# A change to a kernel

A Trainium2 kernel in Tile. Each change is traced through the code before it is run; then its result is given, and at the end why.

## The inputs

From the reference program:

~~~python
D_MODEL = 1024
BATCH = 1
SEQ = 256
DEPTH = 2
DEC_BATCH = 1
DEC_SEQ = 512
PAST_LEN = 128
N_META = 16
BLOCK = 128
WINDOW = 128
ROPE_THETA = 500000.0
MLA_HEADS = D_MODEL // 64
MLA_NOPE = 64
MLA_ROPE = 32
MLA_V = 64
MLA_KV_RANK = 4 * MLA_NOPE
MLA_Q_RANK = 3 * MLA_KV_RANK
GQA_Q_HEADS = 16
GQA_KV_HEADS = 4
GQA_GROUP = GQA_Q_HEADS // GQA_KV_HEADS
GQA_HEAD_DIM = D_MODEL // GQA_Q_HEADS
GQA_ROT = GQA_HEAD_DIM // 4
D_FF = 4 * D_MODEL
N_MLA_LAYERS = (DEPTH + 1) // 2
N_GQA_LAYERS = DEPTH // 2
DN_ALPHA = (2.0 * DEPTH) ** 0.25
DN_BETA = (8.0 * DEPTH) ** -0.25
LN_EPS = 1e-5
RMS_EPS = 1e-6
NEG_INF = -1e30
kernel_name = 'hybrid_mla_swa_sink_encoder'
_drawn_inputs = setup_inputs
def setup_inputs(seed: int = 0) -> dict:
    key = jax.random.key(seed)
    ks = jax.random.split(key, 20)
    def nrm(k, shape, scale):
        return jax.random.normal(k, shape, jnp.float32) * scale
    d = D_MODEL
    a, g = N_MLA_LAYERS, N_GQA_LAYERS
    qkv_out = (GQA_Q_HEADS + 2 * GQA_KV_HEADS) * GQA_HEAD_DIM
    return {
        'x_prompt': nrm(ks[0], (BATCH, SEQ, d), 1.0),
        'x_sample': nrm(ks[1], (DEC_BATCH, DEC_SEQ, d), 1.0),
        'meta_tokens': nrm(ks[2], (N_META, d), 1.0),
        'mla_w_in': nrm(ks[3], (a, d, MLA_Q_RANK + MLA_KV_RANK + MLA_ROPE), d ** -0.5),
        'mla_g_q': 1.0 + nrm(ks[4], (a, MLA_Q_RANK), 0.02),
        'mla_w_uq': nrm(ks[5], (a, MLA_Q_RANK, MLA_HEADS * (MLA_NOPE + MLA_ROPE)), MLA_Q_RANK ** -0.5),
        'mla_g_kv': 1.0 + nrm(ks[6], (a, MLA_KV_RANK), 0.02),
        'mla_w_ukv': nrm(ks[7], (a, MLA_KV_RANK, MLA_HEADS * (MLA_NOPE + MLA_V)), MLA_KV_RANK ** -0.5),
        'mla_w_o': nrm(ks[8], (a, MLA_HEADS * MLA_V, d), DN_BETA * (MLA_HEADS * MLA_V) ** -0.5),
        'gqa_w_qkv': nrm(ks[9], (g, d, qkv_out), d ** -0.5),
        'gqa_sink': nrm(ks[10], (g, GQA_Q_HEADS), 0.5),
        'gqa_w_o': nrm(ks[11], (g, GQA_Q_HEADS * GQA_HEAD_DIM, d), DN_BETA * (GQA_Q_HEADS * GQA_HEAD_DIM) ** -0.5),
        'mlp_w1': nrm(ks[12], (DEPTH, d, D_FF), d ** -0.5),
        'mlp_w2': nrm(ks[13], (DEPTH, D_FF, d), DN_BETA * D_FF ** -0.5),
        'ln1_g': 1.0 + nrm(ks[14], (DEPTH, d), 0.02),
        'ln1_b': nrm(ks[15], (DEPTH, d), 0.02),
        'ln2_g': 1.0 + nrm(ks[16], (DEPTH, d), 0.02),
        'ln2_b': nrm(ks[17], (DEPTH, d), 0.02),
    }
def setup_inputs(seed=0):
    import zlib
    import numpy as np
    out = dict(_drawn_inputs(seed))
    spreads = {}
    factors = {'meta_tokens': 3.944, 'mla_g_q': 8.0, 'mla_g_kv': 8.0, 'gqa_sink': 22.857}
    for name, (base, spread) in spreads.items():
        noise = np.random.default_rng([zlib.crc32(name.encode()), seed]).standard_normal(out[name].shape)
        drawn = base * np.exp(spread * noise) if base else spread * noise
        out[name] = __import__('jax').numpy.asarray(drawn.astype(out[name].dtype))
    for name, factor in factors.items():
        out[name] = (out[name] * factor).astype(out[name].dtype)
    return out
~~~

## The kernel

This version passes the check below. Parts that the changes do not touch are left out, as marked.

~~~python
import math
from contextlib import ExitStack, nullcontext
import numpy as np
import concourse.bass as bass
import concourse.tile as tile
from concourse import mybir
from concourse._compat import with_exitstack
from concourse.masks import make_identity
F32 = mybir.dt.float32
F32R = mybir.dt.float32r
AF = mybir.ActivationFunctionType
ALU = mybir.AluOpType
# ... lines 13 to 17 left out
META = 16
HALF = 400
# ... lines 20 to 25 left out
BLOCKS = [
# ... lines 27 to 32 left out
]
MASK_OFF = [0, 272, 544, 816, 1216, 1616]
MASK_W = 1888
QCH = [[(0, 92), (92, 90), (182, 90)], [(0, 106), (106, 106), (212, 106), (318, 106), (424, 104)]]
UNITS = [[(0, 1, 2)], [(0, 1, 2), (3, 4)]]
IN_ORDER = [6, 7, 8, 0, 1, 2, 3, 4, 5]
# ... lines 39 to 45 stand in the diff
POOL_SQUARES = (2, 5)
POOL_SUMS = 6
SCALE_AHEAD = 3
ATT_PRIORITY, LN_PRIORITY = 30, 300
UP_FIRST = (3, 0, 1, 2)
UPN = len(UP_FIRST)
LAST = 28
GROUPS = [(j, j + 2) for j in range(UPN, LAST, 4)]
TURNS = {1: (0, 0), 2: (0, 1), 3: (1, 0), 5: (1, 1)}
DOWN_ORDERS = ((7, 1, 6, 5, 3, 4, 2), (1, 7, 6, 5, 3, 2, 4))
class Held:
    def __init__(self, tag, make, t=None):
# ... lines 58 to 63 stand in the diff
        self.busy = {}
        self.turns = {tag: [] for tag in bufs}
    def stage(self, tag, make):
        h = Held(tag, make)
        self.bufs[tag] = 1
        self.given[tag], self.turns[tag] = [], [h]
        h.after = set()
        return h
    def held(self, tag, make=None, t=None):
        h = Held(tag, make, t)
        if t is not None:
            self.given[tag].append(h)
        return h
    def task(self, engine, cost, run, reads=(), writes=(), new=(), port=False, ends=()):
        n, deps, held = len(self.tasks), set(), {}
        for x in (*reads, *writes):
            while isinstance(x, tuple):
                x = x[0]
            if isinstance(x, Held):
                held[id(x)] = x
        for h in new:
            self.turns[h.tag].append(h)
        for x in reads:
            w, r = self.last.setdefault(x, [[], []])
            deps.update(w)
            r.append(n)
        for x in writes:
            w, r = self.last.setdefault(x, [[], []])
            deps.update(r or w)
            self.last[x] = [[n], []]
        for h in held.values():
            h.left += 1
            deps.update(h.after)
        for h in ends:
            h.after.add(n)
        self.tasks.append((engine, cost, run, deps - {n}, list(held.values()), port or engine == "POOL"))
    def lag(self, i, k):
        a = self.tasks[i][0]
        return 0 if a == self.tasks[k][0] == "PE" else self.LAG[a]
    def forward(self, deps, after, late):
        tasks, n = self.tasks, len(self.tasks)
        line = [i for i in range(n) if tasks[i][0] == "PE"]
        done, begin, places = {}, {}, []
# ... lines 107 to 111 left out
        at = {id(h): h.t for v in self.given.values() for h in v}
        left = {}
        def start(i):
            e, held, port = tasks[i][0], tasks[i][4], tasks[i][5]
            t = max(ready[i], free[e], free["PORT"] if port else 0.0)
            for h in held:
# ... lines 118 to 123 left out
        while ready:
            starts = sorted((t, late[i], i) for i, t in ((i, start(i)) for i in ready) if t is not None)
            assert starts, "no task can be issued"
            t, _, i = starts[0]
            e, cost, _, _, _, port = tasks[i]
# ... lines 129 to 137 left out
            e, cost, _, _, held, port = tasks[i]
# ... lines 139 to 143 left out
            if port:
                free["PORT"] = t + cost
            for h in held:
                if id(h) not in at:
                    turns[h.tag].remove(h)
                    _, at[id(h)], before = slots[h.tag].pop(0)
                    if before is not None:
                        places.append((before, i))
                left[id(h)] = left.get(id(h), h.left) - 1
                if left[id(h)] == 0:
                    slots[h.tag].append((t + cost + self.LAG[e], at[id(h)], i))
                    slots[h.tag].sort(key=lambda s: s[0])
            for k in after[i]:
                wait[k] -= 1
                if wait[k] == 0:
                    ready[k] = max(done[d] + self.lag(d, k) for d in deps[k])
        assert len(begin) == n
        return begin, at, places
    def order(self, rounds=8):
        tasks, n = self.tasks, len(self.tasks)
        deps = [set(t[3]) for t in tasks]
        line = [i for i in range(n) if tasks[i][0] == "PE"]
        for a, b in zip(line, line[1:]):
            deps[b].add(a)
        after = [[] for _ in range(n)]
        for i in range(n):
            for d in deps[i]:
                after[d].append(i)
        users = {}
        for i, t in enumerate(tasks):
            for h in t[4]:
                users.setdefault(id(h), []).append(i)
        turns = [[] for _ in range(n)]
        for tag, b in self.bufs.items():
            all_ = self.given[tag] + self.turns[tag]
            for x, y in zip(all_, all_[b:]):
                k = users[id(y)][0]
                for i in users[id(x)]:
                    if i < k:
                        turns[i].append(k)
        late = [0.0] * n
        for i in reversed(range(n)):
            late[i] = min([late[k] - self.lag(i, k) for k in after[i] + turns[i]], default=0.0) - tasks[i][1]
        first = min(late)
        late = [x - first for x in late]
        best = None
        for _ in range(rounds):
            begin, at, places = self.forward(deps, after, late)
            end = max(begin[i] + tasks[i][1] for i in begin if tasks[i][0] == "PE")
            if best is None or end < best[0]:
                best = (end, begin, at)
            more = [list(v) for v in after]
            for a, b in places:
                more[a].append(b)
            stop = dict.fromkeys((*self.LAG, "PORT"), end)
            late = [0.0] * n
            for i in sorted(range(n), key=lambda i: -begin[i]):
                e, cost, port = tasks[i][0], tasks[i][1], tasks[i][5]
                t = min([late[k] - self.lag(i, k) for k in more[i]], default=end)
                t = min(t, stop[e], stop["PORT"] if port else end) - cost
                late[i] = t
                stop[e] = t + (cost / 2 if e == "SP" else 0)
                if port:
# ... lines 207 to 217 stand in the diff
                        k = self.at[id(h)]
                        if isinstance(k, int) and (h.tag, k) not in tiles:
                            tiles[h.tag, k] = self.own[h.tag](k)
# ... lines 221 to 227 stand in the diff
        self.raw_bufs, self.ahead = raw_bufs, ahead
        self.places = {None: (pool, "wsp", split_bufs)}
        self.ready = {}
        self.next = 0
    def load(self, parts=1):
        nc = self.nc
        i = self.next
        key, src, n, where = self.specs[i]
# ... lines 236 to 240 left out
        def part(a, b):
            nc.sync.dma_start(raw[:, a:b], src[:, a:b])
            nc.scalar.copy(sp[:, 0, a:b], raw[:, a:b])
            nc.vector.tensor_tensor(sp[:, 1, a:b], raw[:, a:b], sp.bitcast(F32)[:, 0, a:b], ALU.subtract)
        self.parts = [lambda a=a: part(a, a + n // parts) for a in range(0, n, n // parts)]
        if parts == 1:
            self.parts.pop()()
        assert key not in self.ready, key
        self.ready[key] = (i, sp)
        self.next += 1
        return True
    def give(self, key, sp):
        assert self.specs[self.next][0] == key
        self.ready[key] = (self.next, sp)
        self.next += 1
    def get(self, key, ahead=None, keep=False):
        while key not in self.ready:
            assert self.load(), key
# ... lines 259 to 261 left out
        while self.next <= min(i + (self.ahead if ahead is None else ahead), len(self.specs) - 1):
# ... lines 263 to 265 left out
def merged(*parts):
    lists = [list(p) for p in parts]
    order = sorted((((i + 0.5) / len(l), k, i) for k, l in enumerate(lists) for i in range(len(l))))
    for _, k, i in order:
        lists[k][i]()
@with_exitstack
def tile_encoder(ctx: ExitStack, tc: tile.TileContext, ins: dict, y):
    nc = tc.nc
    V, S, G = nc.vector, nc.scalar, nc.gpsimd
    def pool(name, bufs=1, space=None, side=None, stack=ctx):
        kw = dict(name=name, bufs=bufs, reuse_waits="tile")
        if space is not None:
            kw["space"] = space
        if side is not None:
            kw["side"] = side
        return stack.enter_context(tc.tile_pool(**kw))
# ... lines 282 to 316 left out
    def use(key, src, n=1024, where=None):
# ... lines 318 to 325 left out
    for hf in range(2):
# ... lines 327 to 345 left out
    def after(a, b):
# ... lines 347 to 355 left out
    def rstd_bcast(tp, sums, n, count, eps, nm, marks=None):
# ... lines 357 to 359 left out
        for i in range(m):
            for j, v in enumerate(sums):
                last = nc.tensor.matmul(st[:w, i : i + 1], v[:, i * w : (i + 1) * w], ones, start=j == 0, stop=j == len(sums) - 1)
# ... lines 363 to 402 left out
    for _ in range(7):
# ... lines 404 to 407 left out
    cp = pool("cp", stack=att)
# ... lines 409 to 412 left out
    with ExitStack() as st:
# ... lines 414 to 418 left out
        for _ in range(3):
# ... lines 420 to 437 left out
        for o in IN_ORDER:
            w = W.get(("in", o))
            for h in range(2):
# ... lines 441 to 451 left out
                which, first = (0, o == 0) if o < 6 else (1, o == 6)
# ... lines 453 to 484 left out
    ROPE = (64, 0)
# ... lines 486 to 494 left out
    def krope(s):
        for ka, kb in ((272, 400), (400, 800)) if s == 1 else ((0, 272),):
            for e in range(2):
                rows = slice(ROPE[e], ROPE[e] + 32)
# ... lines 499 to 536 left out
    def qnope(s, p, a, b):
        c0, n = SEQ[s][1], b - a
        ps = ps_p(f"qn{s}{p}{a}")
        gemm(ps[:, :n], wq[p], 6, P, 0, cq, (c0 + a, c0 + b))
        for e in range(2):
            rows = slice(64 * e, 64 * e + 64)
# ... lines 543 to 545 left out
    def knope(s, p, a, b):
# ... lines 547 to 549 left out
        ps = ps_p(f"kn{s}{p}{a}")
        gemm(ps[:, :n], wkv[g], 2, 256, (p % 2) * P, ckv, (c0 + a, c0 + b))
        for e in range(2):
            rows = slice(64 * e, 64 * e + 64)
# ... lines 554 to 563 left out
        ps = ps_p(f"v{s}{g}{b0}")
# ... lines 565 to 572 left out
        ps = ps_p(f"vm{g}")
# ... lines 574 to 597 left out
    def soft_items(s, p, u, no, out):
# ... lines 599 to 603 left out
        def one(j, c, es):
# ... lines 605 to 613 left out
            for e in es:
                rows = slice(0, 96) if e == 0 else slice(0, P)
# ... lines 616 to 640 left out
    def av_items(s, p, u, no, Pt):
# ... lines 642 to 649 left out
        def tmain(j, e):
# ... lines 651 to 655 left out
            if s == 1:
                src = [Pt[2 * j + e][:qm, META + k * P : META + (k + 1) * P] for k in range(4)]
                dst = t["PT"][:, e, :, cols]
            else:
                src = [Pt[j][:qm, x, META + k * P : META + (k + 1) * P] for x in range(2) for k in range(2)]
# ... lines 661 to 675 left out
        def avs():
            vt, vm = V_[s, g], vmz[g % 2]
# ... lines 678 to 742 left out
        w, ps = eo[o]
# ... lines 744 to 747 left out
    last = [[lambda k=k: osplit(0, k) for k in ks] for ks in ((0,), (1, 2), (3, 4), (5, 6))]
# ... lines 749 to 751 left out
    first = [lambda: vchunk(0, 0, 0), lambda: vmeta(0), k_piece(0, 0, 0), query_scale]
# ... lines 753 to 803 left out
    for hf in range(2):
# ... lines 805 to 825 left out
    def mlp_middle(mp, sqp, late_sum, T, n, l, tiles, yt=None):
        plan = Plan(
            {"wsp": 3, "wraw": 3, "wx": 1, "w22": 1, "h2": 14, "sq": 6, "w": 8},
            {
                "h2": lambda k: h2_tile(mp, f"{l}_{k}", n),
                "sq": lambda k: sq_tile(sqp, f"{l}_{k}"),
                "w": lambda k: ps_w(f"w{l}_{k}"),
# ... lines 833 to 835 left out
        MM = 183 if n == HALF else 174
        ENGINE = {"DVE": V, "POOL": G}
        plan.busy = {"DVE": 1300.0, "ACT": 300.0, "POOL": 300.0}
        c0 = (0, 0) if l == 0 else (META, 0)
        def new(tag, make=None):
            return plan.held(tag, make)
        def weights(nm):
            return new("wsp", lambda: wp.tile([P, 2, 1024], F32R, tag="wsp", name=f"wsp{nm}", bufs=3))
        def raw(src, nm, tag="wraw"):
# ... lines 845 to 857 left out
        def add(out, a, b, op, engine, get, cost=None):
            def run():
                o, x, y = get()
                ENGINE[engine].tensor_tensor(o, x, y, op)
            plan.task(engine, cost, run, reads=[*a, *b], writes=out)
# ... lines 863 to 928 left out
        def layer_norm():
# ... lines 930 to 936 left out
            def mean():
                plan.task("PE", 690, lambda: nc.tensor.matmul(pm.t[:, :HALF], part, total.t, start=True, stop=True), reads=[total], writes=[pm], new=[pm])
                for o in range(8):
# ... lines 940 to 942 left out
                    if o > 1:
                        v = vs[o % 2]
                        on, cost = ("POOL", 852) if o in POOL_SQUARES else ("DVE", 570)
                        plan.task(on, cost, lambda on=on, v=v, d=d: ENGINE[on].tensor_tensor(v.t, v.t, d.t, ALU.add), reads=[v, d], writes=[v], port=True)
            def sums():
                def run():
                    for i in range(4):
                        for j, v in enumerate(vs):
                            nc.tensor.matmul(st.t[:100, i : i + 1], v.t[:, i * 100 : (i + 1) * 100], ones, start=j == 0, stop=j == 1)
# ... lines 952 to 955 left out
                def run():
                    for i in range(4):
                        nc.tensor.matmul(rb.t[:, i * 100 : (i + 1) * 100], rst[:100, i : i + 1].to_broadcast([100, P]), ident[:100, :100], start=True, stop=True)
# ... lines 959 to 976 left out
        def right_operands(k):
            b12, b22, b11, b21 = [(lambda hf=hf, o=o: acc[:, hf, o, c0[hf] : c0[hf] + n], ("acc", hf, o)) for hf in range(2) for o in (k, 4 + k)]
            def made(X, i, a, b, name, at):
# ... lines 980 to 992 left out
        def up_slab(j, hf, w, steps=(range(8),), between=None):
            ps, d = bank(f"uf{l}_{j}{hf}"), tmp(f"f{l}_{j}{hf}")
            for i, ks in enumerate(steps):
                def run(ks=ks):
                    for k in ks:
                        a = k * P
                        mm3(ps.t[:, :n], w.t[:, 0, a : a + P], w.t[:, 1, a : a + P], h[0][:, hf, k, :n], h[1][:, hf, k, :n], k == 0, k == 7)
# ... lines 1000 to 1011 left out
                    def run(ps=ps, a=a):
                        for o in range(4):
                            nc.tensor.transpose(ps.t[:, o * P : (o + 1) * P], acc[:, hf, 4 * q + o, a : a + P], ident)
# ... lines 1015 to 1025 left out
        def up_pair(j, operands, beside=None):
# ... lines 1027 to 1031 left out
                def run():
                    for k in range(4):
                        a = c.start + k * P
                        mm3(
                            ps.t[:, :n], w.t[:, 0, a : a + P], w.t[:, 1, a : a + P], x[0][:, k0 + k, :n], x[1][:, k0 + k, :n],
                            start and k == 0, stop and k == 3, skip_group_check=True,
                        )
                reads = [*wparts(w, c), *acts(X[1], X[2], range(k0, k0 + 4))]
                plan.task("PE", 12 * MM, run, reads=reads, writes=[ps], new=[ps] if fresh else [])
            def copy(d, ps, f=AF.Copy):
                plan.task("ACT", 500, (lambda: S.copy(d.t[:, :n], ps.t[:, :n])) if f is AF.Copy else (lambda: S.activation(d.t[:, :n], ps.t[:, :n], f)), reads=[ps], writes=[d], new=[d])
# ... lines 1043 to 1054 left out
            X, Y, Z = bank(f"ux{l}_{j}"), bank(f"uy{l}_{j}"), bank(f"uz{l}_{j}")
# ... lines 1056 to 1096 left out
        def down_weights(g, npair):
            w = 512 * npair
            c = slice(0, w)
            src = ins[f"w2b_{l}"][g]
# ... lines 1101 to 1129 left out
        def down_group(g, ops, pairs):
            W7 = {}
            X, Y, Z = ([bank(f"{x}{l}_{g}{q}") for q in range(NQ)] for x in "xyz")
# ... lines 1133 to 1135 left out
                    def run(q=q):
                        for p in ps:
                            op, s, e = ops[p], start and p == 0, stop and p == len(ops) - 1
                            if l == 0:
                                a = p * 512 + q * P
                                mm3(banks[q].t[:, :n], w.t[:, 0, a : a + P], w.t[:, 1, a : a + P], op[x].t[:, 0], op[x].t[:, 1], s, e, skip_group_check=True)
                            else:
                                a = slice(p * 512, (p + 1) * 512)
                                t = slice(q * P, (q + 1) * P)
                                mm3(banks[q].t, op[x].t[:, 0, t], op[x].t[:, 1, t], w.t[:, 0, a], w.t[:, 1, a], s, e, skip_group_check=True)
# ... lines 1146 to 1151 left out
            begin = {1: (X, True, False, 0, 1), 7: (Y, True, False, 1, 0)}
# ... lines 1153 to 1169 left out
        def down_first():
            c, behind = slice(0, 1024), []
# ... lines 1172 to 1177 left out
            if l == 0:
                for i in range(4):
                    w = tile(i)
                    for hf, oo in [(hf, oo) for hf in range(2) for oo in range(2)]:
                        ps, o = bank(f"da{i}{oo}{hf}"), 2 * i + oo
                        def run(w=w, ps=ps, hf=hf, oo=oo):
                            for k in range(4):
                                x, a = F[k, hf].t, k * 256 + oo * P
                                mm3(ps.t[:, :n], w.t[:, 0, a : a + P], w.t[:, 1, a : a + P], x[:, 0], x[:, 1], k == 0, k == 3)
                        plan.task("PE", 12 * MM, run, reads=reads(w, hf), writes=[ps], new=[ps])
                        accumulate(acc[:, hf, o], ps, ("acc", hf, o))
                return
            for r in range(2):
                ws = [tile(2 * r + i) for i in range(2)]
                banks = {}
                for i, t in [(i, t) for t in range(6) for i in range(2)] if r == 0 else [(i, t) for a in (0, 3) for i in range(2) for t in range(a, a + 3)]:
                    if r == i == 0 and t in TURNS:
                        turn(*TURNS[t])
                        for f in behind:
                            f()
                        behind.clear()
                    if i == 0:
                        banks[t] = bank(f"da{r}{t}")
                    def run(w=ws[i], ps=banks[t], i=i, t=t):
                        tok = slice(t % 3 * P, (t % 3 + 1) * P)
                        for k in range(2):
                            x, a = F[2 * i + k, t // 3].t, slice(k * 512, k * 512 + 512)
                            mm3(ps.t, x[:, 0, tok], x[:, 1, tok], w.t[:, 0, a], w.t[:, 1, a], i == k == 0, i == k == 1, skip_group_check=True)
                    plan.task("PE", 6 * 227, run, reads=reads(ws[i], t // 3), writes=[banks[t]], new=[banks[t]] if i == 0 else [])
                    if i == 1:
                        z, name = place(r, t % 3, t // 3)
                        add = lambda z=z, ps=banks[t], name=name: accumulate(z, ps, name)
                        if r == t == 0:
                            behind.append(add)
                        else:
                            add()
# ... lines 1214 to 1228 left out
        for g, js in enumerate(GROUPS):
            down_group(g, [{} for _ in js], js)
        for j in range(LAST, 32, 2):
            up_pair(j, None)
        ahead = []
        for i in range(3):
            c = slice(0, 1024)
# ... lines 1236 to 1243 stand in the diff
            W.give(("dn", 7, i), w.t)
    mlp = ExitStack()
    mp = pool("mp", stack=mlp)
    tx = pool("tx", stack=l0, side="right")
    T = [tx.tile([P, 3, 4, HALF], F32R, tag=f"t{i}", name=f"t{i}") for i in range(2)]
    tiles = {}
# ... lines 1250 to 1252 left out
    NH = 384
    right = [ExitStack() for _ in range(3)]
    xs = [pool("hx1", stack=right[0], side="right"), pool("hx0", stack=right[1], side="right")][::-1]
    H = [[xs[hf].tile([P, 8, HALF], F32R, tag=f"hb{hf}{i}", name=f"hb{hf}{i}") for i in range(2)] for hf in range(2)]
# ... lines 1257 to 1261 left out
    sub, common, first, second = (ExitStack() for _ in range(4))
    at = {}
    def open_projections():
# ... lines 1265 to 1269 left out
        at["V"] = kvp.tile([P, 6, 256], F32, tag="v1", name="v1")
        at["Vm"] = kvp.tile([64, 2, 2, 2, 64], F32, tag="vm1", name="vm1")
        G.memset(at["Vm"], 0.0)
# ... lines 1273 to 1279 left out
    def open_attention():
# ... lines 1281 to 1283 left out
        at["a"] = pool("apa", stack=first)
# ... lines 1285 to 1289 left out
    def open_norm():
        for x in (second, first, common, sub):
            x.close()
        h1p = pool("h1p", stack=h1s, side="right")
        at["h"] = [h1p.tile([P, 2, 8, NH], F32R, tag=f"hc{i}", name=f"hc{i}") for i in range(2)]
# ... lines 1295 to 1298 left out
    def attention1():
        plan = Plan(
# ... lines 1301 to 1308 left out
        plan.busy = {"DVE": 700.0, "ACT": 700.0, "POOL": 300.0}
        DVE, ACT, POOL = lambda n: 150 + 1.05 * n, lambda n: 170 + 0.835 * n, lambda n: 185 + 1.67 * n
        MM = {400: 183, 384: 174, 256: 119}
        both = lambda *names: [(x, y) for x in names for y in ("hi", "lo")]
        st1 = plan.stage("projections", open_projections)
        st2 = plan.stage("attention", open_attention)
        st3 = plan.stage("wide", open_wide)
        st4 = plan.stage("norm", open_norm)
        def new(tag, make=None):
            return plan.held(tag, make)
        def split_to(out, view, name, reads, n, ends=()):
# ... lines 1320 to 1324 left out
        def weights(src, nm, tag="wsp"):
            w = src.shape[-1]
            r = new("wraw", lambda: wp.tile([P, 1024], F32, tag="wraw", name=f"wraw{nm}", bufs=3))
            where = {"wsp": (wp, 3), "wh": (lnp, 1)}[tag]
            d = new(tag, lambda: where[0].tile([P, 2, 1024], F32R, tag=tag, name=f"{tag}{nm}", bufs=where[1]))
            plan.task("SP", 3.6 * w, lambda: nc.sync.dma_start(r.t[:, :w], src), writes=[r], new=[r])
            plan.task("ACT", ACT(w), lambda: S.copy(d.t[:, 0, :w], r.t[:, :w]), reads=[r], writes=[(d, "hi")], new=[d])
            plan.task(
                "DVE", DVE(w), lambda: V.tensor_tensor(d.t[:, 1, :w], r.t[:, :w], d.t.bitcast(F32)[:, 0, :w], ALU.subtract),
                reads=[r, (d, "hi")], writes=[(d, "lo")], port=True,
            )
            return d
        def layer_norm(nm, hf, z, n, gi, bi, ss, out, name, tag, st=(), ends=()):
            pm, sb, rb = (new("w") for _ in range(3))
            sq = [new(tag) for _ in range(8)]
# ... lines 1340 to 1342 left out
            def mean():
                plan.task("PE", 690, lambda: nc.tensor.matmul(pm.t[:, :n], part, ss(), start=True, stop=True), reads=[("ss", hf), *st], writes=[pm], new=[pm], ends=ends)
                for o in range(8):
# ... lines 1346 to 1348 left out
                    plan.task("ACT", ACT(n), lambda o=o, d=d: S.activation(d.t[:, :n], z[:, o], AF.Square), reads=[key, *st], writes=[d], new=[d], ends=ends)
                    if o > 1:
                        v = vs[o % 2]
                        on, e, cost = ("POOL", G, POOL(n)) if o in POOL_SQUARES else ("DVE", V, DVE(n))
                        plan.task(on, cost, lambda e=e, v=v, d=d: e.tensor_tensor(v.t[:, :n], v.t[:, :n], d.t[:, :n], ALU.add), reads=[v, d], writes=[v], port=True, ends=ends)
            def sums():
                def run():
                    for i in range(n // g):
                        for j, v in enumerate(vs):
                            nc.tensor.matmul(sb.t[:g, i : i + 1], v.t[:, i * g : (i + 1) * g], ones, start=j == 0, stop=j == 1)
                plan.task("PE", 700, run, reads=vs, writes=[sb], new=[sb], ends=ends)
# ... lines 1360 to 1362 left out
            def scale():
                def run():
                    for i in range(n // g):
                        nc.tensor.matmul(rb.t[:, i * g : (i + 1) * g], rst[:g, i : i + 1].to_broadcast([g, P]), ident[:g, :g], start=True, stop=True)
                plan.task("PE", 760, run, reads=[("rst", nm)], writes=[rb], new=[rb])
# ... lines 1368 to 1377 left out
        wd = [plan.held("wsp", None, W.get(("dn", 7, i), 0)) for i in range(3)]
        wd.append(weights(ins["w2c_0"][3], "h", "wh"))
        ssb = [new("ssb", lambda hf=hf: lnb.tile([P, HALF], F32, tag="ssb", name=f"ssb{hf}", bufs=1)) for hf in range(2)]
        def down(hf, o, between=None):
            w, ps, a0 = wd[o // 2], new("w"), o % 2 * P
            def run():
                for k in range(4):
                    t, a = tiles[LAST + k][hf], k * 256 + a0
                    mm3(ps.t[:, :HALF], w.t[:, 0, a : a + P], w.t[:, 1, a : a + P], t[:, 0], t[:, 1], k == 0, k == 3)
            plan.task("PE", 12 * MM[HALF], run, reads=[w, *both(w)], writes=[ps], new=[ps], ends=[st1])
            z = acc[:, hf]
            plan.task("DVE", DVE(HALF), lambda: V.tensor_tensor(z[:, o], z[:, o], ps.t[:, :HALF], ALU.add), reads=[ps], writes=[("acc", hf, o)])
            if o:
                sb_ = ssb[hf]
                if o == 1:
                    plan.task("POOL", POOL(HALF), lambda: G.tensor_tensor(sb_.t, z[:, 0], z[:, 1], ALU.add), reads=[("acc", hf, 0), ("acc", hf, 1)], writes=[("ss", hf), sb_], new=[sb_])
                else:
                    on, e, cost = ("POOL", G, POOL(HALF)) if o < POOL_SUMS else ("DVE", V, DVE(HALF))
                    plan.task(on, cost, lambda: e.tensor_tensor(sb_.t, sb_.t, z[:, o], ALU.add), reads=[("acc", hf, o), sb_], writes=[("ss", hf)], port=True)
        def out_b(hf):
            return lambda o: (H[hf][0][:, o], H[hf][1][:, o])
        mean0, sums0, scale0 = layer_norm("b0", 0, acc[:, 0], HALF, 2, 3, lambda: ssb[0].t, out_b(0), "H", "sqb", [ssb[0]], [st2])
        mean1, sums1, scale1 = layer_norm("b1", 1, acc[:, 1], HALF, 2, 3, lambda: ssb[1].t, out_b(1), "H", "sqb", [ssb[1]], [st2])
        def rope(kind, c, hf, w):
            c0 = META if kind == "q" and hf == 0 else 0
            n = HALF - c0
            ps = new("w")
            end = [st2, st3] if hf == 0 else [st3]
            cols = slice(hf * HALF + c0, (hf + 1) * HALF)
            def out():
                if kind == "q":
# ... lines 1409 to 1411 left out
            def step(ks):
                def run():
                    for k in ks:
                        a = k * P
                        mm3(ps.t[:, :n], w.t[:, 0, a : a + P], w.t[:, 1, a : a + P], H[hf][0][:, k, c0:], H[hf][1][:, k, c0:], k == 0, k == 7)
                plan.task("PE", 6 * MM[n], run, reads=[w, *both(w, *[("H", hf, k) for k in ks])], writes=[ps], new=[ps] if ks[0] == 0 else [], ends=end)
                if ks[-1] < 7:
                    return
                rt = new("rt", lambda: xs[1].tile([P, HALF], F32, tag="rt", name=f"rt{kind}{c}{hf}", bufs=2))
                sh = new("sh", lambda: xs[1].tile([P, HALF], F32, tag="sh", name=f"sh{kind}{c}{hf}", bufs=1))
                plan.task(
                    "DVE", DVE(n), lambda: V.tensor_tensor(rt.t[:, :n], ps.t[:, :n], cos1[hf][:, c0:], ALU.mult),
                    reads=[ps, ("rope", 0, hf)], writes=[rt], new=[rt], ends=end,
                )
                plan.task("DVE", DVE(n), lambda: V.stream_shuffle(sh.t[:, :n], ps.t[:, :n], SWAP8), reads=[ps], writes=[sh], new=[sh])
                plan.task(
                    "POOL", 197 + 2.1 * n, lambda: G.tensor_tensor(sh.t[:, :n], sh.t[:, :n], sin1[hf][:, c0:], ALU.mult),
                    reads=[sh, ("rope", 1, hf)], writes=[sh], ends=end,
                )
                plan.task("DVE", DVE(n), lambda: V.tensor_tensor(rt.t[:, :n], rt.t[:, :n], sh.t[:, :n], ALU.add), reads=[rt, sh], writes=[rt], port=True)
# ... lines 1432 to 1437 stand in the diff
                def run(ps=ps, a=a, m=m):
# ... lines 1439 to 1453 stand in the diff
            hf = b // 3
            gp2 = cp // 2
            wide = w == HALF
            nm_ = f"{cp}{b}"
            ap = lambda: at["c"]
            if wide:
                SM = new("smb", lambda: at["b"].tile([P, 4 * HALF], F32, tag="smb", name=f"smb{nm_}", bufs=3))
# ... lines 1461 to 1465 left out
            stages = [st2, st3] if wide else [st2]
            sm = lambda: SM.t[:, : 4 * w].rearrange("p (i w) -> p i w", w=w)
            hs = slice(4 * cp, 4 * cp + 4)
            for ci in range(2):
                ps = [new("w") for _ in range(2)]
                def run(ci=ci, ps=ps):
                    Q, K = at["Q"][cp], at["K"]
                    for x, (i, j) in enumerate(((0, 0), (0, 1), (1, 0))):
                        for gi in range(2):
                            rows = slice(64 * gi, 64 * gi + 64)
                            nc.tensor.matmul(ps[gi].t[:, :w], Q[rows, i, ci, q0 : q0 + P], K[j][rows, gp2, k0 : k0 + w], start=x == 0, stop=x == 2)
                reads = both(("q", 2 * cp + ci, hf), *[("k", gp2, x) for x in kh])
                plan.task("PE", 3 * (120 if w == 272 else 181) + 100 * (1 - ci), run, reads=[st1, *reads], writes=ps, new=ps, ends=[st4])
                for gi in range(2):
                    i = 2 * gi + ci
                    def run(i=i, ps=ps[gi]):
                        mk = at["mask0"] if b == 0 else mask.t[:, MASK_OFF[b] - MASK_OFF[1] : MASK_OFF[b] - MASK_OFF[1] + w]
                        V.tensor_tensor_reduce(sm()[:, i], ps.t[:, :w], mk, 1.0, -3e38, ALU.add, ALU.max, rm.t[:, i : i + 1])
                    plan.task(
                        "DVE", 190 + 1.05 * w, run, reads=[ps[gi], *stages, *([mask] if b else [])], writes=[(SM, i), (rm, i)],
                        new=[SM, rm] if i == 0 else [], ends=[st4],
                    )
            e4 = range(4)
            plan.task(
                "DVE", 160, lambda: V.scalar_tensor_tensor(nm.t, rm.t, -GSCALE, at["nsink"][:, hs], ALU.mult, ALU.min),
                reads=[(rm, i) for i in e4], writes=[nm], new=[nm], ends=[st4],
            )
            plan.task("DVE", 160, lambda: V.tensor_tensor(es.t, at["sink"][:, hs], nm.t, ALU.add), reads=[nm], writes=[es], new=[es])
            for i in e4:
                plan.task(
                    "ACT", 260 + 0.835 * w,
                    lambda i=i: S.activation(sm()[:, i], sm()[:, i], AF.Exp, bias=nm.t[:, i : i + 1], scale=GSCALE, accum_out=rs.t[:, i : i + 1]),
                    reads=[nm, (SM, i)], writes=[(SM, i), (rs, i)], new=[rs] if i == 0 else [], ends=[st4],
                )
            plan.task("ACT", 200, lambda: S.activation(es.t, es.t, AF.Exp), reads=[es], writes=[es])
            plan.task("DVE", 160, lambda: V.tensor_tensor(rs.t, rs.t, es.t, ALU.add), reads=[(rs, i) for i in e4] + [es], writes=[(rs, "r")])
            plan.task("DVE", 180, lambda: V.reciprocal(rs.t, rs.t), reads=[(rs, "r")], writes=[(rs, "r")], ends=[st4])
# ... lines 1503 to 1518 left out
            for i in e4:
# ... lines 1520 to 1523 left out
                on, cost = ("POOL", POOL(w)) if i in GQA_POOL else ("DVE", 220 + 0.52 * w)
                plan.task(on, cost, f, reads=[(rs, "r")], writes=[(SM, i)], port=True, ends=[st4])
            return SM, pk
        def transposes(cp, b, SM, pk):
            _, _, w, _, kbs, _ = BLOCKS[b]
# ... lines 1529 to 1537 left out
            def run(ps=ps):
                for ci in range(2):
                    nc.tensor.transpose(ps.t[:64, ci * P : (ci + 1) * P], pk.t[:, ci * 64 : ci * 64 + 64], ident)
            plan.task("PE", 220, run, reads=[pk], writes=[ps], new=[ps])
            plan.task("ACT", ACT(256), lambda ps=ps: S.copy(PTm.t, ps.t[:64, : 2 * P]), reads=[ps], writes=[PTm], new=[PTm], ends=[st4])
            for x, s0 in enumerate(range(0, len(slots), 4)):
                ps = new("w")
                def run(s0=s0, ps=ps):
                    for n, (gi, k, ci) in enumerate(slots[s0 : s0 + 4]):
                        a = (2 * gi + ci) * w + kbs[k][1]
                        nc.tensor.transpose(ps.t[:, n * P : (n + 1) * P], SM.t[:, a : a + P], ident)
                reads = [(SM, 2 * gi + ci) for gi, _, ci in slots[s0 : s0 + 4]]
                plan.task("PE", 440, run, reads=reads, writes=[ps], new=[ps], ends=[st4])
                plan.task("ACT", ACT(512), lambda s0=s0, ps=ps: S.copy(PT.t[:, s0 * P : s0 * P + 512], ps.t), reads=[ps], writes=[(PT, x)], new=[PT] if x == 0 else [], ends=[st4])
            return PT, PTm, nk
        def outputs(cp, b, PT, PTm, nk):
            q0, _, _, _, kbs, ms = BLOCKS[b]
            gp2 = cp // 2
            ps = new("w")
            def run():
                av = ps.t
                for k in range(nk):
                    for gi in range(2):
                        gc = (2 * gp2 + gi) * 64
                        a = (gi * nk + k) * 256
                        nc.tensor.matmul(
                            av[64 * gi : 64 * gi + 64, :256], at["V"][:, kbs[k][0], gc : gc + 64], PT.t[:, a : a + 256],
                            start=k == 0, stop=False, skip_group_check=True,
                        )
                for gi in range(2):
                    nc.tensor.matmul(av[64 * gi : 64 * gi + 64, :256], at["Vm"][:, ms, gp2, gi], PTm.t, start=False, stop=True, skip_group_check=True)
            reads = [*[(PT, x) for x in range(nk)], PTm, *[("v", k[0]) for k in kbs], *[("vm", ms, x) for x in range(2)]]
            plan.task("PE", 435 * (nk + 1) + 200, run, reads=reads, writes=[ps], new=[ps], ends=[st4])
            out = lambda: (at["Q"][cp][:, 0, :, q0 : q0 + P], at["Q"][cp][:, 1, :, q0 : q0 + P])
            split_to(out, lambda: ps.t[:, :256].rearrange("p (c q) -> p c q", q=P), ("o", cp, b), [ps], 256)
        ssc = new("ssc", lambda: at["q"].tile([P, HALF], F32, tag="ssc", name="ssc"))
        def project(hf, o, w):
            c0, n = (META, NH) if hf == 0 else (0, HALF)
            ps = new("w")
            z = acc[:, hf, :, c0:]
            def step(ks):
                def run():
                    cols = slice(hf * HALF + c0, (hf + 1) * HALF)
                    for k in ks:
                        a, O = k * P, at["Q"][k // 2]
                        mm3(ps.t[:, :n], w.t[:, 0, a : a + P], w.t[:, 1, a : a + P], O[:, 0, k % 2, cols], O[:, 1, k % 2, cols], k == 0, k == 7)
                reads = both(*[("o", cp, 3 * hf + b) for cp in {k // 2 for k in ks} for b in range(3)])
                plan.task("PE", 3 * len(ks) * MM[n], run, reads=[w, *both(w), *reads], writes=[ps], new=[ps] if ks[0] == 0 else [])
                if ks[-1] == 7:
                    plan.task("DVE", DVE(n), lambda: V.scalar_tensor_tensor(z[:, o], z[:, o], ALPHA, ps.t[:, :n], ALU.mult, ALU.add), reads=[ps], writes=[("acc", hf, o)])
                    if o:
                        on, e, cost = ("POOL", G, POOL(n)) if o < POOL_SUMS else ("DVE", V, DVE(n))
                        s = (lambda: ssc.t[:, :n]) if hf == 0 else (lambda: at["late"][:, :n])
                        place = [ssc] if hf == 0 else ["late"]
                        reads = [("acc", hf, o), *([("acc", hf, 0)] if o == 1 else []), *([] if hf == 0 else [st4])]
                        plan.task(
                            on, cost, lambda: e.tensor_tensor(s(), z[:, 0] if o == 1 else s(), z[:, o], ALU.add),
                            reads=reads, writes=[*place, ("ss", 2 + hf)], new=place if hf == 0 and o == 1 else [], port=True,
                            )
            return [lambda ks=ks: step(ks) for ks in (range(k, k + 2) for k in range(0, 8, 2))]
        wq = lambda c, x="": weights(ins["w_q"][c], f"q{c}{x}")
        for hf in range(2):
# ... lines 1600 to 1606 left out
            if o in after0:
                after0[o]()
        for c in range(2):
            w = wq(c)
            for i, f in enumerate(rope("q", c, 0, w)):
                f()
# ... lines 1613 to 1619 stand in the diff
                f()
                if (c, i) == (2, 0):
                    sums1()
                if (c, i) == (2, 2):
                    scale1()
            if c >= FIRST_Q:
                for f in rope("q", c, 1, w):
                    f()
        for c in range(2):
            w = weights(ins["w_k"][c], f"k{c}")
# ... lines 1630 to 1678 stand in the diff
        for o in range(8):
            w = weights(ins["w_o1"][o], f"o1{o}")
            for i, f in enumerate(project(1, o, w)):
                f()
# ... lines 1683 to 1690 stand in the diff
    attention1()
    sub.close()
    l1.close()
    h, sqp, late_sum = at["h"], at["sqp"], at["late"]
    mlp = ExitStack()
    tx = pool("tx1", stack=h1s, side="right")
    T = [tx.tile([P, 3, 4, NH], F32R, tag=f"t{i}", name=f"t1{i}") for i in range(2)]
# ... lines 1698 to 1701 left out
    mlp_middle(mp, sqp, late_sum, T, NH, 1, tiles, yt)
    W.places["last"] = W.places[None]
# ... lines 1704 to 1707 left out
    W.places["held"] = (fin, "wl", 1)
    w = [W.get(("dn", 7, i)) for i in range(4)]
    for t in range(6):
        z = yt[t]
        st6 = fin.tile([P, 2, 6], F32, tag="st6", name=f"st6_{t}", bufs=2)
        for r in range(2):
# ... lines 1714 to 1720 left out
            V.tensor_tensor(z[:, c], z[:, c], ps, ALU.add)
# ... lines 1722 to 1731 left out
        for i in range(2):
            c = slice(i * 512, (i + 1) * 512)
            if t < 5:
                S.mul(z[:, c], z[:, c], rs)
                G.tensor_tensor(z[:, c], z[:, c], gbc[:, 1, c], ALU.add)
            else:
                V.scalar_tensor_tensor(z[:, c], z[:, c], rs, gbc[:, 1, c], ALU.mult, ALU.add)
# ... lines 1739 to 1770 left out
def _layout(a):
# ... lines 1772 to 1795 left out
    wv = _cols(w[:, 1280:], 8)
# ... lines 1797 to 1801 left out
    for l in range(2):
        d[f"w1_{l}"] = chunks(a["mlp_w1"][l])
        w2 = a["mlp_w2"][l]
        rows = lambda j, c=slice(None): w2[j * 128 : (j + 1) * 128, c]
# ... lines 1806 to 1829 left out
def kernel(**inputs):
# ... lines 1831 to 1835 left out
    feed, ins = {}, {}
    for name, a in arrays.items():
        feed[f"in_{name}_dram"] = a
        ins[name] = nc.dram_tensor(f"in_{name}_dram", a.shape, mybir.dt.from_np(a.dtype), kind="ExternalInput").ap()
# ... lines 1840 to 1845 left out
~~~

## The check

Each version is built for the chip and then run in the instruction-level simulator with its race detector on. The run must end, and the outputs must be finite and agree with the reference within bounds. A version can fail by a data race, a semaphore race, a deadlock, NaN or inf, wrong values, a read of memory that it has not written, or a refusal by the build. The simulator fills memory that was never written with NaN and refuses most reads of bytes that still belong to an earlier tile. Tile gives a tile its slot at its first write; tiles of one tag take their slots in the order in which the code first writes them, while other ready work may be reordered; a deadlock over slots is found when the kernel is built. The race detector takes semaphore waits and drains, with what follows from them, as order. Queue order serves between TensorE's matmuls and transposes, except in the row-tile case below; on another engine it does not order a compute instruction's write after an earlier compute instruction's read, whatever the distance. It also counts as data races, when nothing orders them, two engines on one PSUM bank and 32-partition quadrant, reads included; two matmuls from different row tiles of one tiling mode into one bank and quadrant; and two Pool instructions in which different Q7 cores both read or both write the same 16 partitions, the cores being counted from each operand's start partition. A wait on an engine's compute instruction covers its earlier compute instructions. Most reads of SBUF or PSUM bytes last written under another tensor's name are refused, padding included.

## Change 1, to the kernel above

~~~diff
--- before.py
+++ after.py
@@ -39,7 +39,7 @@
 FIRST_Q = 5
 ITEMS = [(cp, b) for b in range(3) for cp in range(4)] + [(cp, 5) for cp in range(4)] + [(cp, b) for cp in range(4) for b in (3, 4)]
 BEHIND_T, BEHIND_A = 2, 1
-KEEP = 2
+BESIDE = (3000, 2000, 2000, 2000, 2800, 2800, 2800)
 GQA_POOL = (1, 3)
 PROBS, TRANSPOSE_LAG = 5, 3
 EARLY = 4
@@ -58,6 +58,7 @@
         self.tag, self.make, self.t, self.left, self.fresh, self.after = tag, make, t, 0, True, ()
 class Plan:
     LAG = {"PE": 190, "DVE": 70, "ACT": 70, "POOL": 90, "SP": 0}
+    last = {}
     def __init__(self, bufs, own):
         self.bufs, self.own, self.tasks, self.last = bufs, own, [], {}
         self.given = {tag: [] for tag in bufs}
@@ -207,11 +208,12 @@
                     stop["PORT"] = t
         self.begin, self.at = best[1:]
         return sorted(self.begin, key=lambda i: self.begin[i])
-    def issue(self):
+    def issue(self, behind=None):
         order = self.order()
+        first, last = Plan.last, {}
         tiles = {}
         for i in order:
-            _, _, run, _, held, _ = self.tasks[i]
+            e, _, run, _, held, _ = self.tasks[i]
             for h in held:
                 if h.t is None:
                     if h.tag in self.own:
@@ -221,7 +223,12 @@
                         h.t = tiles[h.tag, k] if isinstance(k, int) else k
                     else:
                         h.t = h.make()
-            run()
+            f = getattr(run(), "ins", None)
+            if f is not None:
+                if behind is not None and e in first:
+                    behind(f, first.pop(e))
+                last[e] = f
+        Plan.last = last
 class Weights:
     def __init__(self, nc, pool, specs, raw_bufs, split_bufs, ahead):
         self.nc, self.pool, self.specs = nc, pool, specs
@@ -1236,8 +1243,9 @@
             r, w = raw(ins[f"w2c_{l}"][i], f"{l}c{i}"), weights(f"{l}c{i}")
             split_weights(w, c, r, c)
             ahead.append(w)
+            w.left += 1
         with tc.manual_schedule(engines={mybir.EngineType.PE, mybir.EngineType.DVE, mybir.EngineType.Activation, mybir.EngineType.Pool, mybir.EngineType.SP}):
-            plan.issue()
+            plan.issue(after if l else None)
         for j in range(LAST, 32):
             tiles[j] = [x.t for x in tiles[j]]
         for i, w in enumerate(ahead):
@@ -1432,6 +1440,7 @@
                 split_to(out, lambda: rt.t[:, :n], (kind, c, hf), [rt, st1], n, ends=[st3])
             return [lambda ks=ks: step(ks) for ks in (range(k, k + 2) for k in range(0, 8, 2))]
         def values(hf, wv):
+            steps = []
             for kind, i, a in [(("m", 0, 0), ("b", 0, 16), ("b", 1, 144), ("b", 2, 272)), (("b", 3, 0), ("m", 1, 128), ("b", 4, 144), ("b", 5, 272))][hf]:
                 ps = new("w")
                 m = META if kind == "m" else P
@@ -1439,15 +1448,18 @@
                     for k in range(8):
                         r = [wv[k // 4].t[:, x, (k % 4) * 256 : (k % 4 + 1) * 256] for x in range(2)]
                         mm3(ps.t[:m, :256], H[hf][0][:, k, a : a + m], H[hf][1][:, k, a : a + m], r[0], r[1], k == 0, k == 7)
-                reads = [*wv, *both(*wv), *both(*[("H", hf, k) for k in range(8)])]
-                plan.task("PE", 24 * MM[256], run, reads=reads, writes=[ps], new=[ps], ends=[st2, st3] if hf == 0 else [st3])
-                if kind == "b":
-                    plan.task("ACT", ACT(256), lambda ps=ps, i=i: S.copy(at["V"][:, i], ps.t[:, :256]), reads=[ps, st1], writes=[("v", i)])
-                else:
+                def step(kind=kind, i=i, ps=ps, run=run):
+                    reads = [*wv, *both(*wv), *both(*[("H", hf, k) for k in range(8)])]
+                    plan.task("PE", 24 * MM[256], run, reads=reads, writes=[ps], new=[ps], ends=[st2, st3] if hf == 0 else [st3])
+                    if kind == "b":
+                        plan.task("ACT", ACT(256), lambda: S.copy(at["V"][:, i], ps.t[:, :256]), reads=[ps, st1], writes=[("v", i)])
+                        return
                     for x in range(2):
                         rows = slice(32 * x, 32 * x + META)
-                        src = lambda ps=ps: ps.t[:META, :256].rearrange("p (a b c) -> p a b c", a=2, b=2)
-                        plan.task("ACT", 350, lambda x=x, i=i, rows=rows, src=src: S.copy(at["Vm"][rows, i, :, x], src()[:, :, x]), reads=[ps, st1], writes=[("vm", i, x)])
+                        src = lambda: ps.t[:META, :256].rearrange("p (a b c) -> p a b c", a=2, b=2)
+                        plan.task("ACT", 350, lambda x=x, rows=rows: S.copy(at["Vm"][rows, i, :, x], src()[:, :, x]), reads=[ps, st1], writes=[("vm", i, x)])
+                steps.append(step)
+            return steps
         mask = new("mask", lambda: at["c"].tile([P, MASK_W - MASK_OFF[1]], F32, tag="mask", name="mask"))
         def scores(cp, b):
             q0, k0, w, mo, kbs, _ = BLOCKS[b]
@@ -1613,7 +1625,8 @@
                 if (c, i) == (0, 3):
                     mean1()
         wv = [weights(ins["w_v"][i], f"v{i}") for i in range(2)]
-        values(0, wv)
+        for f in values(0, wv):
+            f()
         for c in range(2, 8):
             w = wq(c)
             for i, f in enumerate(rope("q", c, 0, w)):
@@ -1630,49 +1643,47 @@
             for hf in range(2):
                 for f in rope("k", c, hf, w):
                     f()
-        wv = [weights(ins["w_v"][i], f"v{i}b") for i in range(2)]
-        values(1, wv)
         plan.task("SP", 3700, lambda: nc.sync.dma_start(mask.t, ins["mask"][:, MASK_OFF[1] :]), reads=[st2], writes=[mask], new=[mask])
         def fill():
+            wv = [weights(ins["w_v"][i], f"v{i}b") for i in range(2)]
+            for f in values(1, wv):
+                yield 24 * MM[256], f
             for c in range(FIRST_Q):
                 w = wq(c, "b")
                 for f in rope("q", c, 1, w):
-                    f()
-                    yield "q", c
+                    yield 6 * MM[HALF], f
+            yield 0, None
             for o in range(8):
                 w = weights(ins["w_o1"][o], f"o0{o}")
                 for f in project(0, o, w):
-                    if o < 8 - KEEP:
-                        f()
-                        yield "o", o
-                    else:
-                        kept.append(f)
-            yield "end", 0
-        kept = []
+                    yield 6 * MM[NH], f
         steps = fill()
-        n_q, n_o = 4 * FIRST_Q, 4 * (8 - KEEP)
         behind = BEHIND_T + BEHIND_A
-        begin = 12 + behind
         soft, turned = {}, {}
-        done = 0
+        time, done = 0.0, 0.0
+        through = False
+        def some(upto):
+            nonlocal done, through
+            while done < upto and not (through and n < 12 + behind):
+                cost, f = next(steps)
+                done += cost
+                if f is None:
+                    through = True
+                else:
+                    f()
         for n in range(len(ITEMS) + behind):
             if n < len(ITEMS):
                 soft[n] = scores(*ITEMS[n])
-            upto = -(-n_q * min(n + 1, 14) // 14) if n < begin else n_q + -(-n_o * (n + 1 - begin) // (len(ITEMS) + behind - begin))
-            half = (upto - done + 1) // 2
-            def some(k):
-                for _ in range(k):
-                    next(steps)
-            some(half)
+            time += BESIDE[min(n // 4, len(BESIDE) - 1)]
+            some(time - BESIDE[0] / 2)
             if 0 <= n - BEHIND_T < len(ITEMS):
                 turned[n - BEHIND_T] = transposes(*ITEMS[n - BEHIND_T], *soft.pop(n - BEHIND_T))
-            some(upto - done - half)
-            done = upto
+            some(time)
+            if n == 12 + behind - 1:
+                time = done
             if 0 <= n - behind < len(ITEMS):
                 outputs(*ITEMS[n - behind], *turned.pop(n - behind))
-        for _ in steps:
-            pass
-        for f in kept:
+        for _, f in steps:
             f()
         mean2, sums2, scale2 = layer_norm("c0", 0, acc[:, 0, :, META:], NH, 4, 5, lambda: ssc.t[:, :NH], lambda o: (at["h"][0][:, 0, o], at["h"][1][:, 0, o]), "h", "sqc", [ssc, st4])
         after1 = {(0, 3): mean2, (2, 2): sums2, (3, 0): scale2}
@@ -1683,8 +1694,10 @@
                 if (o, i) in after1:
                     after1[o, i]()
         ahead = [weights(ins["w1_1"][j], f"up{j}") for j in UP_FIRST[:2]]
+        for w in ahead:
+            w.left += 1
         with tc.manual_schedule(engines={mybir.EngineType.PE, mybir.EngineType.DVE, mybir.EngineType.Activation, mybir.EngineType.Pool, mybir.EngineType.SP}):
-            plan.issue()
+            plan.issue(after)
         for j, w in zip(UP_FIRST, ahead):
             W.give(("up", j), w.t)
     psum_phase(w=8)
~~~

### Trace

1. Hunks in order.
 - Constants: `KEEP` is removed; `BESIDE` holds seven per-item time budgets.
 - `Plan`: a class attribute `last`. `issue(behind)` records the last instruction per engine and calls `behind` on the first one of the next plan.
 - `mlp_middle`: `w.left += 1` on three held `wsp` tiles; `issue(after if l else None)`.
 - `values`: returns four closures instead of tracing at once (tag `w`, tiles `V`, `Vm`).
 - `values(0, wv)`: its closures are called immediately.
 - Fill loop: the `v{i}b` weights and `values(1)` move into the generator; pacing goes by cost instead of by counts of steps; `kept` disappears.
 - End: two ahead tiles get `left += 1`; `issue(after)`.

2. Does the class attribute `last` collide with the dependency table `self.last`? `__init__` still assigns `self.last` on the instance, which shadows the class. `issue` reads and writes `Plan.last` by class name. Separate objects.

3. The ordering edges: `f = getattr(run(), "ins", None)` gives None for a `def run()` that returns nothing, so only lambdas' instructions are recorded. `first.pop(e)` fires once per engine and joins a new instruction to one from an earlier plan. If `after(a, b)` puts a behind b, no cycle can result. Its body is left out; nothing printed contradicts this reading.

4. `w.left += 1`: `forward` returns a slot when `left[id(h)] == 0`. With the extra count the ahead tiles keep their slots to the end of the plan. In `mlp_middle` three of three `wsp` slots stay held; in `attention1` two of three. The ahead tiles' tasks are traced after every other `wsp` user, so they come last in `turns`. The part of `start` that picks turns is left out, so no failure can be derived there.

5. Closures in `values`: `run` binds `ps`, `a`, `m` by default arguments; `step` binds `kind`, `i`, `ps`, `run`. The `Vm` lambda binds `x` and `rows`, and takes `i` and `src` from its own call of `step`. No late binding. The `new("w")` calls only build `Held` objects; the turn is taken inside `task`, in call order.

6. Dependencies come from `task`: a read gathers `w` from `self.last`, that is, only writers already traced. A read traced before its writer gets no edge; the writer then depends on the reader instead. So every value must be traced before its consumer, and the moved work needs that counted.

7. First consumer of the moved `values(1)`: `outputs` reads `("v", k[0])` and `("vm", ms, x)`. Costs are 24*119 = 2856 per step.
 - n=0: time 3000. `some(1500)` runs step 1, done 2856; `some(3000)` runs step 2, done 5712.
 - n=1: time 6000. `some(4500)` runs nothing; `some(6000)` runs step 3, done 8568.
 - n=2: time 9000. `some(7500)` runs nothing; `some(9000)` runs step 4, done 11424.
 The earliest `outputs` is at n=3 (`behind` = 3). All four V steps are traced by then, so V and Vm are safe.

8. Next the queries. `for c in range(FIRST_Q)` gives c = 0..4, half 1, four steps each at 6*183 = 1098, so 20 steps. The main loop traces half 1 only under `if c >= FIRST_Q`, so c = 0..4 for half 1 exist nowhere else in the printed code. The output is made only on the fourth step, after `if ks[-1] < 7: return`. Cumulative done after k steps is 11424 + 1098k; completion of c=4 needs k=20.

9. Who reads them first? `ITEMS` has 12 entries for b = 0..2, then indices 12, 13, 14, 15 are (0,5), (1,5), (2,5), (3,5). `scores` sets `hf = b // 3` = 1 for b=5 and reads `("q", 2 * cp + ci, hf)`:
 - item 12: c = 0, 1
 - item 13: c = 2, 3
 - item 14: c = 4, 5
 - item 15: c = 6, 7
 `scores(*ITEMS[n])` stands at the top of the trip, before `time +=` and `some`.

10. Running the pacing:
 - n=0..3 add 3000 each, to 12000; n=4..7 add 2000 each, to 20000; n=8..11 add 2000 each, to 28000.
 - End of n=11: the smallest k with 11424 + 1098k >= 28000 is 16 (15 gives 27894), done 28992. So c = 0..3 are complete.
 - n=12: scores needs c = 0, 1, present. Time 30000; `some(28500)` runs nothing; `some(30000)` runs step 17, done 30090.
 - n=13: scores needs c = 2, 3, present. Time 32000; `some(30500)` runs step 18, done 31188; `some(32000)` runs step 19, done 32286.
 - n=14: `scores(2, 5)` is traced now, with 19 of 20 steps done. Step 20, which holds the last two k of c=4 and its `split_to`, comes only in `some(34000 - 1500)` of this same trip, after the scores.

11. Is the shortfall real, given that the old pacing worked? Old: `-(-n_q * min(n + 1, 14) // 14)` is 20 at n=13, exactly one trip before item 14. The new budget stops at 19, since 32286 already exceeds 32000. The guard `through and n < 12 + behind` only delays the `project` steps; nothing forces the query steps to finish before item 14.

12. Consequence: the score matmul for cp=2, ci=0, b=5 reads `Q[rows, i, ci, q0 : q0 + P]` in half 1 of c=4. Its key `("q", 4, 1)` has no writer, so no edge forms. PE tasks follow code order (`for a, b in zip(line, line[1:])`), so this matmul precedes step 20's matmuls, and the DVE/ACT split writing Q comes later still. No cycle arises: the writer simply waits for the reader. Could those Q columns have been filled otherwise? The printed `memset` covers only `at["Vm"]`; the allocation lines of Q are left out, and no printed line writes that slice earlier.

13. The rest: at n=14 `through` turns true only after the 0-cost yield; n = 12 + behind - 1 = 14 resets `time = done`; the remaining project steps read `("o", ...)` of half 0, whose outputs end at item 11, traced at n=14. The final `for _, f in steps` would call None only if the marker were still pending; at n=14 `some(34000)` passes it, since done is then 33384 < 34000.

14. Weighing: the edge helper and slot holds show no fault. The query fill falls one step short of item 14 under every schedule, so the scores read Q bytes not yet written by the projection. The forecast is a refused read of unwritten or stale tile bytes, met before any wrong output could be compared.

Verdict before the run: it reads memory that it has not written, or goes out of bounds (chance of passing: 7 in 100).

### Result

The version read memory that it had not written, or went out of bounds.

~~~text
RuntimeError: Attempt to read data for sbuf tensor q1_2_10454 (id: 820) accessed memory that's potentially conflicting with
  - h2_0_7_6343 (line 832, id: 619)
~~~

## Trying a fix

Step 10 found it: q1_2 is likely `at["Q"][2]`, which `scores(2, 5)` reads before query step 20 is traced; those bytes still belong to h2_0_7. The repair must trace every query step before item 14, whatever `BESIDE` holds, so a guard serves better than a larger budget.

~~~diff
--- before.py
+++ after.py
@@ -1674,4 +1674,6 @@
         for n in range(len(ITEMS) + behind):
             if n < len(ITEMS):
+                while ITEMS[n][1] > 2 and 2 * ITEMS[n][0] + 1 >= FIRST_Q - 1 and not through:
+                    some(done + 1)
                 soft[n] = scores(*ITEMS[n])
             time += BESIDE[min(n // 4, len(BESIDE) - 1)]
~~~

At item 14 the guard runs step 20 (`done` 33384), then the marker; `through` ends the loop, and projections still wait for n = 15. The writers of c = 4 now precede its scores, so the dependency forms. Only one query step moves, within the same trip, and tile counts stay the same. The remaining risk is a second fault that the early stop hid, such as one in the new edges or held slots. Chance of passing: 86 in 100.

The patched version passed the check.

The run bears out the cause and the forecast: with step 20 traced before item 14's scores, the refused read is gone; the patched version was not run on a chip. The patch cures the fault and gives up only the cost budget at that one step. The guard covers the scores of item 14 and of the later items whatever `BESIDE` holds; items 12 and 13, and the value steps before the first `outputs`, still rest on the budgets, which suffice as printed.

## Why change 1 failed

The rule that decides is in `task`: a read depends only on writers already traced; and `order` keeps PE tasks in code order. Before the change a count of steps, complete one trip ahead, protected these scores; a cost budget gives no such bound. A chip (not run) would be harmed too: the code gives that matmul no wait on the later write, so it would take leftover bytes as queries.

The trace in hindsight. The forecast was right. Steps 8 to 10 decided it, and step 6 gave the rule. Steps 3 and 4 rested on left-out bodies (`after`, `start`), and step 12 on the left-out allocation of Q; the result, with the passing patch, settles that last doubt, since the bytes still belonged to an earlier tile. The edge helper and the slot holds stay in the patched version, which passed.

To carry over. When tracing order is paced by a budget and dependencies form only on writers already traced, run the budget trip by trip and compare each consumer with its last producer step; one step short leaves a read with no edge.
